# A change to a kernel

A Trainium2 kernel in Tile. Each change is traced through the code before it is run; then its result is given, and at the end why.

## The inputs

From the reference program:

~~~python
D_MODEL = 1024
BATCH = 1
SEQ = 512
DEPTH = 2
GRID_W = 64
CTX_LEN = 256
N_MIXERS = 2
N_ATTN_LAYERS = (DEPTH + N_MIXERS - 1) // N_MIXERS
N_RET_LAYERS = DEPTH // N_MIXERS
HEAD_DIM = 64
N_HEADS = D_MODEL // HEAD_DIM
N_KV_HEADS = N_HEADS // 4
GQA_GROUP = N_HEADS // N_KV_HEADS
WINDOW = 128
ATTN_BLOCK = 128
ATTN_PROJ = (N_HEADS + 2 * N_KV_HEADS) * HEAD_DIM
RET_HEADS = D_MODEL // 256
RET_QK_DIM = D_MODEL // RET_HEADS
RET_V_DIM = 2 * D_MODEL // RET_HEADS
RET_VWIDTH = 2 * D_MODEL
RET_CHUNK = 128
RET_PROJ = 2 * D_MODEL + 2 * RET_VWIDTH
D_FF = -(-8 * D_MODEL // (3 * 256)) * 256
ROPE_BASE = 10000.0
EPS = 1e-6
NEG_INF = -1e30
kernel_name = 'hybrid_swa_sink_retention_dit'
_drawn_inputs = setup_inputs
def setup_inputs(seed: int = 0) -> dict:
    key = jax.random.key(seed)
    ks = jax.random.split(key, 19)
    f32 = jnp.float32
    def nrm(k, shape, scale):
        return jax.random.normal(k, shape, f32) * scale
    gamma = 1.0 - 2.0 ** (-5.0 - np.arange(RET_HEADS))
    decay_init = jnp.asarray(np.log(gamma / (1.0 - gamma)), dtype=f32)
    return {
        'x': nrm(ks[0], (BATCH, SEQ, D_MODEL), 1.0),
        'c': nrm(ks[1], (BATCH, D_MODEL), 1.0),
        'ctx': nrm(ks[2], (BATCH, CTX_LEN, D_MODEL), 1.0),
        'c_ctx': nrm(ks[3], (D_MODEL,), 1.0),
        'ada_w': nrm(ks[4], (DEPTH, D_MODEL, 6 * D_MODEL), 0.5 * D_MODEL ** -0.5),
        'ada_b': nrm(ks[5], (DEPTH, 6 * D_MODEL), 0.02),
        'norm1_g': 1.0 + nrm(ks[6], (DEPTH, D_MODEL), 0.02),
        'norm2_g': 1.0 + nrm(ks[7], (DEPTH, D_MODEL), 0.02),
        'ffn_w_in': nrm(ks[8], (DEPTH, D_MODEL, 2 * D_FF), D_MODEL ** -0.5),
        'ffn_w_out': nrm(ks[9], (DEPTH, D_FF, D_MODEL), D_FF ** -0.5),
        'attn_w_qkv': nrm(ks[10], (N_ATTN_LAYERS, D_MODEL, ATTN_PROJ), D_MODEL ** -0.5),
        'attn_q_norm': 1.0 + nrm(ks[11], (N_ATTN_LAYERS, HEAD_DIM), 0.02),
        'attn_k_norm': 1.0 + nrm(ks[12], (N_ATTN_LAYERS, HEAD_DIM), 0.02),
        'attn_sink': nrm(ks[13], (N_ATTN_LAYERS, N_HEADS), 0.5),
        'attn_w_o': nrm(ks[14], (N_ATTN_LAYERS, N_HEADS * HEAD_DIM, D_MODEL), (N_HEADS * HEAD_DIM) ** -0.5),
        'ret_w_qkvg': nrm(ks[15], (N_RET_LAYERS, D_MODEL, RET_PROJ), D_MODEL ** -0.5),
        'ret_decay_logit': decay_init[None, None, :] + nrm(ks[16], (N_RET_LAYERS, 2, RET_HEADS), 0.01),
        'ret_gn_g': 1.0 + nrm(ks[17], (N_RET_LAYERS, RET_VWIDTH), 0.02),
        'ret_w_o': nrm(ks[18], (N_RET_LAYERS, RET_VWIDTH, D_MODEL), RET_VWIDTH ** -0.5),
    }
def setup_inputs(seed=0):
    import zlib
    import numpy as np
    out = dict(_drawn_inputs(seed))
    spreads = {}
    factors = {'norm1_g': 7.681,
     'norm2_g': 6.412,
     'attn_q_norm': 8.0,
     'attn_k_norm': 8.0,
     'attn_sink': 8.0,
     'ret_gn_g': 8.0}
    for name, (base, spread) in spreads.items():
        noise = np.random.default_rng([zlib.crc32(name.encode()), seed]).standard_normal(out[name].shape)
        drawn = base * np.exp(spread * noise) if base else spread * noise
        out[name] = jnp.asarray(drawn.astype(out[name].dtype))
    for name, factor in factors.items():
        out[name] = (out[name] * factor).astype(out[name].dtype)
    return out
~~~

## The kernel

This version passes the check below. Parts that the changes do not touch are left out, as marked.

~~~python
import math
from contextlib import ExitStack
import concourse.bass as bass
import concourse.tile as tile
from concourse import mybir
from concourse._compat import with_exitstack
F32 = mybir.dt.float32
F32R = mybir.dt.float32r
BF16 = mybir.dt.bfloat16
AF = mybir.ActivationFunctionType
ALU = mybir.AluOpType
P = 128
# ... lines 13 to 42 left out
def dit_kernel(ctx, tc, xT, cT, crow, small, consts, masks, tabs0, tabs1, jtab, adaQ, adaN, adaT, wst, out):
    nc = tc.nc
    mult, add, sub = ALU.mult, ALU.add, ALU.subtract
# ... lines 46 to 50 left out
    rp = ctx.enter_context(tc.tile_pool(name="rp", bufs=1, reuse_waits="tile"))
    psJ = ctx.enter_context(tc.tile_pool(name="psJ", bufs=1, reuse_waits="tile", space=PSUM))
    def T(pool, cols, tag, bufs, dt=F32):
        return pool.tile([P, cols], dt, tag=tag, bufs=bufs, name=tag)
    def pj(n=512):
# ... lines 56 to 75 left out
    def after(ins, others):
        for o in others:
            tc.add_manual_dep(ins.ins, o.ins.name, order, reason="table set turn")
# ... lines 79 to 83 left out
        ins = nc.scalar.activation(*args, **kw)
# ... lines 85 to 88 left out
        ins = nc.scalar.activation(out_, in_, AF.Silu)
# ... lines 90 to 96 left out
    def w_raw(pool=None, bufs=2):
        raw = T(pool or rp, 1024, "wraw", bufs)
        nc.sync.dma_start(raw, wst[wpos[0]])
        wpos[0] += 1
        return raw
    def w_parts(pool, own=2):
        bufs = own
# ... lines 104 to 109 left out
    def next_w(pool, own=2, raw=None, behind=(), low=()):
        raw = raw or w_raw()
        hi, lo = w_parts(pool, own)
        after(nc.scalar.copy(hi, raw), behind)
        after(nc.vector.tensor_tensor(lo, raw, hi, op=sub), low)
# ... lines 115 to 118 left out
        after(nc.tensor.matmul(o, whi, xhi, start=first, stop=False), behind)
# ... lines 120 to 125 left out
        for k in range(KT):
            for w, o in zip(ws, os):
                ins = mm3(o, (w[0][:, k * P:(k + 1) * P], w[1][:, k * P:(k + 1) * P]), hs[k], k == 0, k == KT - 1)
            if k == at and between:
                between([ins])
    def split(t, hi, lo):
        nc.scalar.copy(hi, t)
        return nc.vector.tensor_tensor(lo, t, hi, op=sub)
    def load_stream(s, first=0, end=KT):
        res = []
        if s == 0:
            for k in range(KT):
                t = T(rp, 512, "res", 12)
                nc.sync.dma_start(t, xT[:, k, :])
                res.append(t)
        else:
            for k in range(first, end, 2):
                t = T(rp, 512, "res", 12)
                nc.sync.dma_start(t.rearrange("p (a n) -> p a n", a=2), cT[:, k:k + 2, :])
                res += [t[:, 0:SC], t[:, SC:2 * SC]]
        return res
    def t_sq(n):
        return T(rp, 512, "sq", 2)[:, :n]
    def t_hn(n):
        return T(rp, 512, "hn", 2)[:, :n]
    def t_y(s):
        return T(rp, NTOK[s], f"y{s}", 1)
    def neg_half_rstd(y, z, tot, count):
        first = lnexp(y, tot, AF.Ln, scale=1.0 / count, bias=eps)
        lnexp(y, y, AF.Exp, scale=-0.5)
        square = nc.scalar.activation(z, y, AF.Square, scale=0.5 / math.sqrt(count))
        nc.vector.scalar_tensor_tensor(z, tot, count * EPS, z, add, mult)
        nc.vector.scalar_tensor_tensor(y, z, -0.75, y, add, mult)
        return first, square
    ssq = [None, None]
    def add_square(s, k, t, c=slice(None), eng=nc.vector, tmp=t_sq, fresh=True):
        if k == 0:
            if fresh:
                ssq[s] = t_y(s)
            return nc.scalar.activation(ssq[s][:, c], t[:, c], AF.Square)
        sq = tmp(NTOK[s])[:, c]
        ins = nc.scalar.activation(sq, t[:, c], AF.Square)
        eng.tensor_tensor(ssq[s][:, c], ssq[s][:, c], sq, op=add)
        return ins
    def rms(s, c=slice(None), bank=pj, behind=()):
        y = ssq[s][:, c]
        n = y.shape[1]
        tot = bank()[:, :n]
        after(nc.tensor.matmul(tot, ones, y, start=True, stop=True), behind)
        return neg_half_rstd(y, t_sq(n), tot, D)
    hpool = [None]
    def t_h(s):
        return T(hpool[0], 512, ("h", "hc")[s], (16, 8)[s], F32R)
    def off_grid(pool, cols):
        nc.gpsimd.memset(T(pool, cols, "off%d" % cols, 1), 0.0)
    def h_tiles(s):
        hi = t_h(s)
        if s == 0:
            return hi, t_h(s)
        return hi[:, 0:SC], hi[:, SC:2 * SC]
    def modulate(l, s, which, k, res, h, c=slice(None), t=None, behind=()):
        y = ssq[s][:, c]
        if t is None:
            t = t_hn(y.shape[1])
        after(nc.vector.scalar_tensor_tensor(t, res[k][:, c], acol[l, s, which][:, k:k + 1], y, mult, mult), behind)
        hi, lo = h[0][:, c], h[1][:, c]
        b = mods[l, s][:, 3 * which, k:k + 1]
        nc.scalar.activation(hi, t, AF.Identity, bias=b)
        return nc.vector.scalar_tensor_tensor(lo, t, b, hi, add, sub)
    def norm_mod(l, s, which, res):
        h = []
        for k in range(KT):
            h.append(h_tiles(s))
            last = modulate(l, s, which, k, res, h[k])
        return h, last
    def gated_add(s, l, part, d, o, res):
        return nc.vector.scalar_tensor_tensor(res[d], o, mods[l, s][:, part, d:d + 1], res[d], mult, add)
    def cond_rows(pool):
        cr = T(pool, 2048, "crow", 1)
        nc.sync.dma_start(cr, crow.broadcast_to([P, 2048]))
# ... lines 206 to 214 stand in the diff
        for s in streams:
            junk = T(rp, 1024, "y0", 1, BF16) if l else T(room, 1024, "junk", 1, BF16)
            tiled.append(nc.vector.tensor_tensor_reduce(junk, w, cr[:, s * 1024:(s + 1) * 1024], 1.0,
                                                 sm_t[:, C_ADAB + l * 48 + j:C_ADAB + l * 48 + j + 1], mult, add,
                                                        mods[l, s][:, part, d:d + 1]))
            after(tiled[-1], behind)
    A = ExitStack()
    psA = A.enter_context(tc.tile_pool(name="psA", bufs=1, reuse_waits="tile", space=PSUM))
    hpool[0] = A.enter_context(tc.tile_pool(name="hA", bufs=1, reuse_waits="tile", side="right"))
    pT = lambda: T(psA, 512, "pT", 2)
    pO = lambda: T(psA, 512, "pO", 1)
    def cond_columns(pool):
        t = T(pool, 256, "ccol", 1).rearrange("p (k c) -> p k c", c=32)
        nc.vector.memset(t, 0.0)
        silu(t[:, :, 0:2], sm_t[:, C_C:C_C + 16].rearrange("p (k s) -> p k s", s=2))
        return t
    ccol = cond_columns(hpool[0])
    ln_exp_turn()
    def unit_load(u):
        w = []
        for kk in range(4):
            w.append(T(st_p, 1024, "adan", 8))
            nc.sync.dma_start(w[kk], adaN[u, kk])
        return [t[:, a * 512:(a + 1) * 512] for t in w for a in range(2)]
    def ada_unit(u, w, bank=pT, ccol=ccol):
        part, d0 = u // 2, u % 2 * 4
        o = bank()[:, 0:P]
        for k in range(KT):
            for j in range(4):
                nc.tensor.matmul(o[32 * j:32 * j + 32, :], ccol[:, k, :], w[k][:, j * P:(j + 1) * P],
                                 start=k == 0, stop=k == KT - 1)
        rows = t_sq(P)
        nc.scalar.copy(rows, o)
        def finish():
            t = bank()[:, 0:P]
            nc.tensor.transpose(t, rows, ident)
            tv = t.rearrange("p (j c) -> p c j", c=32)
            for s in range(2):
                nc.vector.tensor_tensor(mods[0, s][:, part, d0:d0 + 4], tv[:, s, :],
                                        sm_t[:, C_ADAB + 4 * u:C_ADAB + 4 * u + 4], op=add)
        return finish
    def ada_quarter_load(q):
        w = [T(st_p, 1024, "adan", 8) for _ in range(4)]
        for i in (2, 3, 0, 1):
            nc.sync.dma_start(w[i], adaQ[q, i // 2, i % 2])
        return w
    def quarter_product(o, w, part):
        for k2 in range(4):
            for j in range(4):
                k = 2 * k2 + j // 2
                c0 = (k % 4) * 256 + j % 2 * P
                nc.tensor.matmul(o[32 * j:32 * j + 32, part * P:(part + 1) * P], ccol[:, k, :],
                                 w[2 * part + k // 4][:, c0:c0 + P], start=k2 == 0, stop=k2 == 3)
    def quarter_columns(q, t, s, parts=(0, 1)):
        tv = t.rearrange("p (f h d c) -> p c h f d", f=2, h=2, d=2)
        bias = sm_t[:, C_ADAB:C_ADAB + 16].rearrange("p (f d) -> p f d", f=2)[:, :, 2 * q:2 * q + 2]
        f = slice(parts[0], parts[-1] + 1)
        col = mods[0, s][:, f, 2 * q:2 * q + 2]
        nc.vector.tensor_tensor(col, tv[:, s, 0, f], bias[:, f], op=add)
        nc.vector.tensor_tensor(col, tv[:, s, 1, f], col, op=add)
        if 1 in parts:
            fold_gain(0, s, 0, 2 * q, 2 * q + 2)
    def ada_quarter(q, w, copy, scale_fill, shift_fill, middle=None):
        o, t = pT()[:, 0:256], pT()[:, 0:256]
        scales, shifts = (T(st_p, P, "rows", 2) for _ in range(2))
        quarter_product(o, w, 1)
        copy(scales, o[:, P:])
        scale_fill()
        nc.tensor.transpose(t[:, P:], scales, ident)
        quarter_columns(q, t, 0, (1,))
        if middle:
            middle()
        quarter_product(o, w, 0)
        nc.scalar.copy(shifts, o[:, 0:P])
        shift_fill()
        nc.tensor.transpose(t[:, 0:P], shifts, ident)
        return lambda: quarter_columns(q, t, 0, (0,)), lambda: quarter_columns(q, t, 1)
    AK = ExitStack()
    akv = AK.enter_context(tc.tile_pool(name="akv", bufs=1, reuse_waits="tile"))
    psS = ExitStack()
# ... lines 295 to 297 left out
    h, raw = [[], []], []
# ... lines 299 to 302 left out
    def raw_cols(i, c):
        return raw[i][:, c] if i < 2 else raw[i][c.start // 512][:, c.start % 512:c.start % 512 + c.stop - c.start]
# ... lines 305 to 308 left out
    def low(i, c):
# ... lines 310 to 313 left out
    raw = [T(rp, 1024, "wraw", 2) for _ in range(2)]
    raw += [key_room(), key_room()]
# ... lines 316 to 384 left out
    def values(s, q, tiles=None):
# ... lines 386 to 399 left out
    def key_room_w(raw=None, behind=()):
        if raw is None:
            raw = w_raw()
            raw = raw[:, 0:512], raw[:, 512:1024]
        hi, lo = [], []
        for c in range(2):
            hi.append(T(akv, 512, "k", 8, F32R))
            lo.append(T(akv, 512, "k", 8, F32R))
            after(nc.scalar.copy(hi[c], raw[c]), behind)
            nc.vector.tensor_tensor(lo[c], raw[c], hi[c], op=sub)
# ... lines 410 to 439 left out
    with tc.manual_schedule(engines={mybir.EngineType.PE, mybir.EngineType.DVE, mybir.EngineType.Activation}):
# ... lines 441 to 452 left out
        hidden0(0, 0, 1, between=(lambda: low(0, quarters[0]), lambda: low(1, quarters[0])), shifts=c0)
# ... lines 454 to 456 left out
        low(2, HEAD)
# ... lines 458 to 462 left out
        hidden0(0, 2, 3, between=(lambda: low(0, quarters[1]), lambda: low(1, quarters[1])), shifts=c0, at=1)
        c1()
        high(2, BACK)
        low(2, BACK)
# ... lines 467 to 469 left out
        low(0, quarters[2])
        low(1, quarters[2])
# ... lines 472 to 481 left out
        low(3, HEAD)
        keys(0, 2)
        hidden0(1, 0, 1)
        low(0, quarters[3])
        low(1, quarters[3])
# ... lines 487 to 497 left out
        low(3, BACK)
# ... lines 499 to 541 left out
    def make_q(j, w=None, raw=None, behind=()):
        w = w or cut(next_w(None, 0, raw, behind, behind))
# ... lines 544 to 711 left out
    for piece in make_q(1, raw=q_raw[1], behind=[key_last[1]]):
# ... lines 713 to 716 left out
    streams = []
    def load_streams():
        context = load_stream(1)
        streams.extend(((0, load_stream(0)), (1, context)))
# ... lines 721 to 739 left out
    def last_room_w():
        raw, lo = w_raw(), T(akv, 1024, "rope0", 1, F32R)
        hi = [T(akv, 512, "k", 8, F32R) for _ in range(2)]
        for c in range(2):
            cs = slice(512 * c, 512 * c + 512)
            after(nc.scalar.copy(hi[c], raw[:, cs]), copied[-1:])
            nc.vector.tensor_tensor(lo[:, cs], raw[:, cs], hi[c], op=sub)
        return [(hi[k // 4][:, k % 4 * P:k % 4 * P + P], lo[:, k * P:k * P + P]) for k in range(KT)]
    def out_part(s, d, k0, k1, bank=pj):
# ... lines 749 to 754 left out
        ins = gated_add(s, 0, 2, d, begun[s, d], streams[s][1])
        add_square(s, d, streams[s][1][d])
# ... lines 757 to 830 left out
    (_, xr), (_, cres) = streams
# ... lines 832 to 854 left out
    psF = F.enter_context(tc.tile_pool(name="psF", bufs=1, reuse_waits="tile", space=PSUM))
    Q = ExitStack()
    hq = Q.enter_context(tc.tile_pool(name="hq", bufs=1, reuse_waits="tile", side="right"))
    fp = F.enter_context(tc.tile_pool(name="fp", bufs=1, reuse_waits="tile"))
# ... lines 859 to 914 left out
        rounded[0] = nc.scalar.copy(a[:, c], t)
        return nc.vector.tensor_tensor(a[:, c.start + WIDE:c.stop + WIDE], t, a[:, c], op=sub)
    def project_half(w, i, tag):
        o = bank(tag)
        project(w, [A[k, i] for k in range(KT)], o)
        return o
    def gate_half(w, i):
        t = t_hn(384)
        silu(t, project_half(w, i, "X"))
        return t
    def plain(w, ts=()):
        a = new_act()
        ts = [*ts, *(gate_half(w[0], i) for i in range(len(ts), 2))]
        for i in range(2):
            finish_half(a, i, ts[i], project_half(w[1], i, "Y"))
        return a
    def first_two(w, w1):
        a, ts = new_act(), []
        for i in range(2):
            X, Y = bank("X"), bank("Y")
            project_pair(w, [A[k, i] for k in range(KT)], (X, Y), None if i else context_shape)
            t = t_sq(384)
            silu(t, X)
            finish_half(a, i, t, Y)
            if i == 0:
                ts.append(gate_half(w1[0], 0))
                w1.append(spare_w(context_scaled[3:4], context_scaled[3:4]))
        return a, plain(w1, ts)
    def raw_turn():
        raws[0] += 1
        return w_raw(None if raws[0] % 3 else fp, 2 if raws[0] % 3 else 1)
    def ada_next(behind):
        if ada_q and f >= ADA_FROM:
            ada_tile(*ada_q.pop(0), cr, [behind], fp)
    last_product, copies, rounded, copied_up = [None], [], [None], []
    def seven(middle=None):
        g, u = raw_turn(), raw_turn()
        l_, r_ = slice(0, 512), slice(512, 1024)
        b11 = w_parts(fp, 1)
        after(nc.scalar.copy(b11[0], g), copied_up if f == PLAIN + 1 else [])
        nc.vector.tensor_tensor(b11[1], g, b11[0], op=sub)
        t1 = T(fp, 512, "bhi", 1, F32R), T(fp, 512, "blo", 1, F32R)
        nc.vector.tensor_tensor(g[:, l_], u[:, l_], g[:, l_], op=sub)
        split(g[:, l_], *t1)
        nc.vector.tensor_tensor(g[:, l_], u[:, r_], g[:, l_], op=sub)
        nc.vector.tensor_tensor(g[:, r_], g[:, r_], g[:, l_], op=sub)
        b24 = w_parts(fp, 1)
        high = nc.scalar.copy(b24[0], g)
        half = nc.vector.tensor_tensor(b24[1], g, b24[0], op=sub)
        if middle:
            for ins in thirds:
                after(ins, [high])
            middle()
        nc.vector.tensor_tensor(u[:, l_], u[:, r_], u[:, l_], op=sub)
        b3 = w_parts(fp, 1)
        third = nc.scalar.copy(b3[0], u)
        nc.vector.tensor_tensor(b3[1], u, b3[0], op=sub)
        if cr:
            ada_next(half)
        X, Y, Z = bank("X"), bank("Y"), bank("Z")
        c11, c12, c22, c21 = t_hn(384), t_hn(384), t_sq(384), t_sq(384)
        a = new_act()
        product(Y, operand["11"], b11, 0, True)
        ins = [nc.scalar.copy(c11, Y)]
        after(rounded[0], ins)
        after(third, ins)
        product(X, operand["12"], b11, 512, True)
        nc.vector.tensor_tensor(c11, c11, X, op=add)
        silu(c11, c11)
        product(Y, operand[2], b24, 0, False)
        copies[:] = [nc.scalar.copy(c12, Y)]
        product(Z, operand[1], t1, 0, True)
        copies.append(nc.scalar.copy(c21, Z))
        product(Y, operand[3], b3, 0, False)
        copied_up[:] = [nc.scalar.copy(c22, Y)]
        nc.vector.tensor_tensor(c22, c22, c21, op=add)
        product(Z, operand[4], b3, 512, False)
        nc.vector.tensor_tensor(c12, c12, Z, op=add)
        finish_half(a, 0, c12, c11)
        last_product[0] = product(Y, operand["22"], b24, 512, False)
# ... lines 995 to 1004 stand in the diff
        for c in range(2):
            hi, lo = (T(ep, 768, "aq", 8, F32R)[:, 0:512] for _ in range(2))
            src = raw[:, 512 * c:512 * c + 512]
            after(nc.scalar.copy(hi, src), copies[:1])
            nc.vector.tensor_tensor(lo, src, hi, op=sub)
            w[0].append(hi)
            w[1].append(lo)
        copies.pop(0)
        return w
    def out_products(o, wd, c0, acts, c, step, behind=(), ks=None):
        gsz = len(acts)
        for k in ks or range(gsz):
            a, b = divmod(c0 + k * step, 512)
            ws = [x[a][:, b:b + P] if isinstance(x, list) else x[:, c0 + k * step:c0 + k * step + P] for x in wd]
            mm3(o, ws, (acts[k][:, c], acts[k][:, c.start + WIDE:c.stop + WIDE]), k == 0, k == gsz - 1,
                () if k else behind)
    def output(acts):
        nd = 1024 // (len(acts) * P)
        w = []
        for d in range(KT):
            if len(w) * nd <= d:
                w.append(next_w(fp, 1, raw_turn()))
            for s, res, c in streams:
                o = bank("Z")[:, 0:SC] if s else pj()
                out_products(o, w[d // nd], d % nd * P, acts, c, nd * P)
                ins = gated_add(s, 0, 5, d, o, res)
                if cr and s == 0 and d % 2:
                    ada_next(ins)
    def last_output(acts):
        w, added, begun = [], [], []
        def sum_up(s, d, o, res, part, fresh):
            added.append(nc.vector.scalar_tensor_tensor(res[d][:, part], o, mods[0, s][:, 5, d:d + 1],
                                                        res[d][:, part], mult, add))
            add_square(s, d, res[d], part, eng=nc.gpsimd if s else nc.vector, fresh=fresh)
        for s, res, c, part in ((0, xr, HALVES[0], HALVES[0]), (1, cres, slice(SX, WIDE), slice(0, SC)),
                                (0, xr, HALVES[1], HALVES[1])):
            for d in range(KT):
# ... lines 1042 to 1047 stand in the diff
                else:
                    begun.append(o)
                    out_products(o, w[0], d * P, acts, c, 2 * P, last_product, range(3))
                    if not d:
                        continue
# ... lines 1053 to 1060 stand in the diff
                    rms(0, HALVES[0], lambda: bank("X"))
                elif d == 2 and c.start and not s:
                    rms(1, bank=lambda: bank("Y"))
    def unit(u):
        w = [T(hq, 768, "aq", 20)[:, 0:512] for _ in range(KT - 4 * (u == 11))]
        if u == 11:
            more = T(fp, 2048, "crow", 1)
            w += [more[:, i * 512:(i + 1) * 512] for i in range(4)]
# ... lines 1069 to 1075 stand in the diff
    wsel[0] = 0
    raws = [0]
    cr = None
    w01 = [next_w(fp, 1)]
    latent_shape(w01)
    first = first_two(w01, [next_w(fp, 1, low=shaped[-1])])
    columns = cond_columns(hq)
    ends = [unit(10), unit(11)]
    token_sums()
    f, prev = 0, None
    for gsz in FFN_GROUPS:
        acts = []
        for i in range(gsz):
            if f < PLAIN:
                acts.append(first[f])
                if f == 1:
                    ends.pop(0)()
            else:
                a, end = seven(last_sum if f == PLAIN else None)
                acts.append(a)
                if f == PLAIN:
                    ends.pop(0)()
                    cr = cond_rows(fp)
                if i or f == PLAIN + 2:
                    ada_next(end)
            if i == 0 and prev is not None:
# ... lines 1102 to 1107 stand in the diff
    hpool[0] = H.enter_context(tc.tile_pool(name="hR", bufs=1, reuse_waits="tile", side="right"))
    wsel[0] = 2
    last_output(prev)
    F.close()
    E.close()
    for l, s, w in ((1, 0, 0), (1, 1, 0), (1, 0, 1)):
        fold_gain(l, s, w)
    wsel[0] = 0
    R = ExitStack()
    hS = H.enter_context(tc.tile_pool(name="hS", bufs=1, reuse_waits="tile", side="right"))
    psR = R.enter_context(tc.tile_pool(name="psR", bufs=1, reuse_waits="tile", space=PSUM))
    qw = R.enter_context(tc.tile_pool(name="qw", bufs=1, reuse_waits="tile"))
    qa = R.enter_context(tc.tile_pool(name="qa", bufs=1, reuse_waits="tile"))
    qp = R.enter_context(tc.tile_pool(name="qp", bufs=1, reuse_waits="tile"))
    W4 = lambda n: T(psR, 512, n, 2)
    h_sum = [(T(hS, 512, "sA", 16, F32R), T(hS, 512, "sA", 16, F32R)) for _ in range(KT)]
    h_first = [T(hpool[0], 512, "aq", 12, F32R) for _ in range(4)]
    h_rest = [(T(hpool[0], 512, "aq", 12, F32R), T(hpool[0], 512, "aq", 12, F32R)) for _ in range(4)]
    chunk_base = wpos[0]
    def chunk(i, own=False):
        raw = T(qw, 1024, "wx", 4) if own else T(rp, 1024, "wraw", 2)
        nc.sync.dma_start(raw, wst[i])
        return raw
    def split_chunk(raw, behind=(), low=()):
        hi, lo = w_parts(qp)
        after(nc.scalar.copy(hi, raw), behind)
        last_split[0] = nc.vector.tensor_tensor(lo, raw, hi, op=sub)
        after(last_split[0], low)
        return hi, lo
    last_split, hm = [None], []
    def t_qk(dt=F32R):
        return T(hpool[0], 512, "qk", 8, dt)
    def operands(first, sums):
        def of(n):
            if isinstance(n, int):
                return lambda k: [a[:, HALVES[n % 2 if n < 3 else n == 3]] for a in sums[2 * k + (n in (2, 3))]]
            return lambda k: first(4 * (n[1] == "2") + k, int(n[0]) - 1)
        return of
    def token_sums(hm, part, sh2, sums, behind=()):
        q1, q2 = HALVES
        shift = mods[1, 0][:, part]
        nc.vector.tensor_tensor(sh2[:, 0:4], shift[:, 0:4], shift[:, 4:8], op=add)
        for k in range(4):
            t1, t2 = hm[k], hm[k + 4]
            after(nc.vector.scalar_tensor_tensor(t2[:, q2], t1[:, q2], sh2[:, k:k + 1], t2[:, q2], add, add), behind)
            nc.vector.tensor_tensor(t1[:, q2], t1[:, q1], t1[:, q2], op=sub)
            nc.vector.scalar_tensor_tensor(t1[:, q1], t2[:, q2], shift[:, k:k + 1], t1[:, q1], sub, sub)
            nc.vector.scalar_tensor_tensor(t2[:, q1], t2[:, q1], shift[:, k + 4:k + 5], t1[:, q1], add, sub)
            for i, t in enumerate((t2, t1)):
                last = split(t, *sums[2 * k + i])
        return last
    def first_quarters(k, half):
        if k < 4:
            return h_first[k][:, 0:SC], h_first[k][:, SC:2 * SC]
        return [a[:, HALVES[half]] for a in h_rest[k - 4]]
    quarter_of = operands(first_quarters, h_sum)
    def latent_norm(ks, half, behind=()):
        b, y, c = mods[1, 0], ssq[0], HALVES[half]
        for k in ks:
            if not half:
                hm.append(t_qk(F32))
            t = hm[k][:, c]
            after(nc.vector.scalar_tensor_tensor(t, xr[k][:, c], acol[1, 0, 0][:, k:k + 1], y[:, c], mult, mult), behind)
            if k < 4 and half:
                continue
            hi, lo = first_quarters(k, half)
            nc.scalar.activation(hi, t, AF.Identity, bias=b[:, 0, k:k + 1])
            nc.vector.scalar_tensor_tensor(lo, t, b[:, 0, k:k + 1], hi, add, sub)
    h_ctx = []
    def context_norm():
        h, last = norm_mod(1, 1, 0, cres)
        h_ctx.extend(h)
        return last
    def context_half(i):
        return lambda k: h_ctx[4 * i + k]
    def product_q(o, a, w, first):
        for k in range(4):
            xhi, xlo = a(k)
            for e in range(2):
                ws = slice(k * 256 + e * P, k * 256 + e * P + P)
# ... lines 1188 to 1191 left out
    def product_v(os, a, w, first, tiles=(0, 1)):
# ... lines 1193 to 1242 left out
        ins = product_v(Y, quarter_of("11"), w, True, (0,))
# ... lines 1244 to 1256 left out
    b11, Yv, vt, ins = values_first(b11)
    rms(0, HALVES[1], bank=pj, behind=[ins])
    for hd in range(RH):
# ... lines 1260 to 1347 left out
        for ins in [] if hd else late:
# ... lines 1349 to 1458 left out
        def turned(c):
            for e, (hi, lo) in enumerate(yt):
# ... lines 1461 to 1463 left out
                low = nc.vector.scalar_tensor_tensor(lo[:, c], t, gn, hi[:, c], mult, sub)
            return high, low
# ... lines 1466 to 1506 left out
        def first_weights(room, behind=(), low=()):
            raw = w_raw()
            hi, lo = room()
            ahead.append((hi, lo))
            after(nc.scalar.copy(hi, raw), behind)
            after(nc.vector.tensor_tensor(lo, raw, hi, op=sub), low)
# ... lines 1513 to 1542 left out
        scaled.append(rms(0, HALVES[0], behind=behind)[1])
# ... lines 1544 to 1547 left out
    psF = F.enter_context(tc.tile_pool(name="psF", bufs=1, reuse_waits="tile", space=PSUM))
    fa = F.enter_context(tc.tile_pool(name="fa", bufs=1, reuse_waits="tile"))
    fp = F.enter_context(tc.tile_pool(name="fp", bufs=1, reuse_waits="tile"))
# ... lines 1551 to 1563 left out
        muls.append(nc.vector.tensor_tensor(t, t, uo, op=mult))
# ... lines 1565 to 1580 left out
    def seven(added, behind=()):
# ... lines 1582 to 1586 left out
        after(nc.vector.tensor_tensor(b11[1], g, b11[0], op=sub), behind)
        split(u[:, 512:1024], *b22)
        sums = quarter_sums(g, u)
        if added:
            after(sums[0], muls[-1:])
            after(sums[1], added[:1])
        for (hi, lo), t, i in ((b14, g, 1), (b32, u, 2)):
            after(nc.scalar.copy(hi, t), finished[-1:] if added else [])
            after(nc.vector.tensor_tensor(lo, t, hi, op=sub), added[i:i + 1])
        X, Y, Z = (T(psF, 512, n, 2)[:, 0:SC] for n in "XYZ")
# ... lines 1597 to 1619 left out
    def output(acts, final):
# ... lines 1621 to 1623 left out
        for d in range(KT):
# ... lines 1625 to 1631 left out
            added.append(gated_add(0, 1, 5, d, o, xr))
# ... lines 1633 to 1635 left out
    f, prev, added = 0, None, []
    for gsz in FFN_GROUPS:
        acts = []
        for i in range(gsz):
            if f < 2:
                acts.append(first[f])
            elif f == 2:
                w = [next_w(fp, behind=scaled), next_w(fp, behind=done[-1:], low=done[-1:])]
                token_sums(hm, 3, sh2, sA, done[7:8])
                acts.append(plain(w))
            else:
                acts.append(seven(added if f == 3 else [], finished[-1:] + added[2:3] if f == 4 else []))
# ... lines 1648 to 1776 left out
~~~

## The check

Each version is built for the chip and then run in the instruction-level simulator with its race detector on. The run must end, and the outputs must be finite and agree with the reference within bounds. A version can fail by a data race, a semaphore race, a deadlock, NaN or inf, wrong values, a read of memory that it has not written, or a refusal by the build. The simulator fills memory that was never written with NaN and refuses most reads of bytes that still belong to an earlier tile. Tile gives a tile its slot at its first write; tiles of one tag take their slots in the order in which the code first writes them, while other ready work may be reordered; a deadlock over slots is found when the kernel is built.

## Change 1, to the kernel above

~~~diff
--- before.py
+++ after.py
@@ -206,9 +206,10 @@
         for i in range(2):
             silu(cr[:, i * 1024:(i + 1) * 1024], cr[:, i * 1024:(i + 1) * 1024])
         return cr
-    tiled = []
+    tiled, tile_streams = [], []
     def ada_tile(l, part, d, streams, cr, behind, room, w=None):
         j = part * 8 + d
+        tile_streams.append(streams)
         if w is None:
             w = T(room, 1024, "adaw", 1 if l else 3)
         (nc.gpsimd if l else nc.sync).dma_start(w, adaT[l, j])
@@ -995,10 +996,12 @@
         silu(c21, Y)
         return a, finish_half(a, 1, c22, c21)
     streams = ((0, xr, slice(0, SX)), (1, cres, slice(SX, WIDE)))
+    spared = []
     def spare_w(behind=(), low=()):
         raw, w = w_raw(), (T(fp, 1024, "wraw", 1, F32R), T(fp, 1024, "adaw", 1, F32R))
         after(nc.scalar.copy(w[0], raw), behind)
-        after(nc.vector.tensor_tensor(w[1], raw, w[0], op=sub), low)
+        spared[:] = [nc.vector.tensor_tensor(w[1], raw, w[0], op=sub)]
+        after(spared[0], low)
         return w
     def token_room_w():
         raw, w = raw_turn(), ([], [])
@@ -1042,6 +1045,9 @@
                 if len(w) * 2 <= d:
                     w.append((token_room_w, token_room_w, lambda: next_w(fp, 1, raw_turn()),
                               lambda: spare_w(added[1:2]))[len(w)]())
+                    if len(w) == 4:
+                        for ins in last_tile:
+                            after(ins, spared)
                 o = bank("Z")[:, 0:SC] if d % 2 else pj(SC)
                 if s or c.start or d > 1:
                     out_products(o, w[d // 2], d % 2 * P, acts, c, 2 * P, last_product)
@@ -1053,8 +1059,6 @@
                     for i, p in enumerate(begun):
                         out_products(p, w[0], i * P, acts, c, 2 * P, ks=(3,))
                     sum_up(s, 0, begun[0], res, part, True)
-                    for ins in tiled[-2:]:
-                        after(ins, added)
                 sum_up(s, d, o, res, part, s == 1 or c.start == 0)
                 if s and d == 2:
                     ln_exp_turn()
@@ -1069,7 +1073,7 @@
         for k in range(KT):
             nc.sync.dma_start(w[k], adaN[u, k // 2][:, k % 2 * 512:k % 2 * 512 + 512])
         return ada_unit(u, w, pj, columns)
-    ada_q = []
+    ada_q, last_tile = [], []
     for i in range(2 * KT):
         ada_q += [(1, 2 + (2 * i + e) // KT, (2 * i + e) % KT, (0,)) for e in range(2)]
         ada_q.append((1, i // KT, i % KT, (0, 1)))
@@ -1102,6 +1106,7 @@
                 output(prev)
             f += 1
         prev = acts
+    last_tile += tiled[-len(tile_streams[-1]):]
     assert not ada_q
     Q.close()
     H = ExitStack()
~~~

### Trace

1. The hunks in order.
 - Hunk 1 adds the Python list `tile_streams`; each `ada_tile` call appends its `streams` argument. No memory is touched.
 - Hunk 2 adds the list `spared`. `spare_w` stores its VectorE subtraction there and still applies `low`. The tiles are unchanged: `T(fp, 1024, "wraw", 1, F32R)` and `T(fp, 1024, "adaw", 1, F32R)`.
 - Hunk 3, in `last_output`, gives each instruction of `last_tile` a manual edge to `spared` once the fourth weight pair exists.
 - Hunk 4 removes the edge from `tiled[-2:]` to `added`.
 - Hunk 5 creates `last_tile` beside `ada_q`.
 - Hunk 6 fills `last_tile` from the end of `tiled`, after the group loop.
 - No shape, bank, pool size or tag is added, so no space sum is needed.

2. Which instructions does `last_tile` hold? The queue is built for `i` in 0..15. The first trip adds `(1, 2, 0, (0,))`, `(1, 2, 1, (0,))`, `(1, 0, 0, (0, 1))`. At `i = 8` it adds `(1, 4, 0, (0,))`, `(1, 4, 1, (0,))`, `(1, 1, 0, (0, 1))`. At `i = 15` it adds parts 5 with `d` 6 and 7, and then `(1, 1, 7, (0, 1))`. That is 48 entries, popped from the front. `assert not ada_q` says all have been popped before `last_output(prev)`. The last call therefore has `streams == (0, 1)`, and `tiled[-len(tile_streams[-1]):]` is `tiled[-2:]`. These are the same two `tensor_tensor_reduce` instructions that the removed lines named. The name `streams` inside `ada_tile` is the parameter, so the later rebinding of the outer `streams` does not matter. The list is extended in place before `last_output` runs, so the closure sees two entries.

3. Which buffer do these two read? `ada_next` calls `ada_tile(*ada_q.pop(0), cr, [behind], fp)` with no `w`, so `w = T(room, 1024, "adaw", 1 if l else 3)` is taken with `room = fp` and `l = 1`. That is tag `adaw` in pool `fp`, one slot. The GpSimd-issued `dma_start(w, adaT[l, j])` writes it, and both reductions read it as their first tensor input. Their junk output is `T(rp, 1024, "y0", 1, BF16)`, tag `y0` in `rp`, also one slot.

4. When does `spare_w` run, and is `spared` the right instruction? Its first call is in `first_two`, long before the last tile; `spared[:]` is overwritten by each later call. In `last_output` the weight makers are indexed by `len(w)`: `token_room_w` at `d = 0`, `token_room_w` at `d = 2`, `next_w` at `d = 4`, and `lambda: spare_w(added[1:2])` at `d = 6` of the first pass. The test `if len(w) * 2 <= d` is then `6 <= 6`. After the append `len(w)` is 4 and the new block runs. In later passes `4 * 2 <= d` is false for `d` up to 7, so the block runs exactly once. At that moment `spared` holds the subtraction that writes `w[1]`, the new `adaw` tile. The list `spared` is defined before `spare_w` and is neither empty nor undefined here.

5. Which way does the new edge point? `after(ins, others)` calls `tc.add_manual_dep(ins.ins, o.ins.name, order, ...)`. Its uses fix the meaning: `after(nc.scalar.copy(w[0], raw), behind)` holds the copy until `behind`, and `after(tiled[-1], behind)` holds the reduction behind the FFN instruction passed in. So `after(ins, spared)` with `ins` in `last_tile` holds both reductions of the last ada tile until the `spare_w` subtraction. An edge to an instruction traced later is no novelty in itself: the removed lines held the same reductions behind `added`, also traced later. The definition of `order` is left out, but every kind of edge here orders the two instructions.

6. Can the subtraction precede the reductions? Its output is `T(fp, 1024, "adaw", 1, F32R)`, the same pool, tag and single slot as the last ada tile. Tiles of one tag are first written in code order, so the last ada tile takes the slot at its DMA, and the `spare_w` tile takes it only after that tile is released. A release depends on all accessors of the tile, and those are the DMA and the two reductions. So the subtraction waits for both reductions by the slot. By step 5 both reductions wait for the subtraction. The cycle is two edges long:
 - reduction → (manual edge) waits for `nc.vector.tensor_tensor(w[1], raw, w[0], op=sub)`;
 - that subtraction → (slot `adaw`, `bufs` 1) waits for the reduction.

7. Could the slot be a different one, so that the cycle opens? The dtype differs, F32 against F32R, but the tag is the key and slots are shared by tag. Both tiles come from the `fp` pool of the FFN phase in force: `spare_w` and `ada_next` both name `fp`, and the second `fp` binding comes after `F.close()`, which follows `last_output`. The count of 1 is given at both sites. Could the subtraction take the slot before the last ada tile? That would break the code order of first writes within the tag. The `low` list is empty and adds nothing. The cycle stays closed.

8. Was the earlier edge free of this? The old lines ran at the moment when `added` held the first `gated_add`-like instruction, `scalar_tensor_tensor(res[0]...)` of the first pass. That instruction writes `res` and reads a PSUM bank and `mods[0, s]`; nothing shown ties it to the `adaw` slot. It uses weight pair `w[0]` from `token_room_w`, whose tiles are in `ep` with tag `aq`. So reductions behind `added[0]`, then the subtraction behind the reductions, was a chain without a loop. The change moved the target from an instruction before the slot's reuse to the very instruction that reuses the slot.

9. The `y0` slot gives a second loop to check. `sum_up(0, 0, ...)` calls `add_square` with `fresh=True`, and `ssq[0] = t_y(0)` is a new `y0` tile in `rp`, one slot. Its first writer is the ScalarE `Square`, which must wait for the junk tiles of the last reductions. These now wait for the `d = 6` subtraction, whose high half is copied on ScalarE behind `added[1:2]`. `Square` of `d = 0` stands earlier in the code than that copy. If ScalarE kept code order here it would form another cycle; the scheduler may reorder ready work, so this one is only possible. It does not alter the finding of step 6.

10. The remaining places. Removing the old edge takes away an ordering hint only; the reductions' data and slot dependencies are tracked by the framework, so no race follows. `after(spared[0], low)` passes the same instruction as before. `spared` and `tile_streams` hold no device state. No new operand reaches an engine, so no legality question arises.

11. Weighing. The cycle of step 6 is certain on every schedule, since each edge is fixed by the code: one is manual, the other is the release of a single-slot tag. The loop of step 9 is only possible. A slot deadlock is found while the kernel is built, before any value, race or unwritten read can be met. The forecast is a deadlock.

Verdict before the run: it deadlocks (chance of passing: 3 in 100).

### Result

The version deadlocked.

~~~text
DeadlockException: Deadlock detected!
Tile adaw_9208 (needed by I-9210, InstTensorTensor from kernel.py::1003) is waiting for a slot of tag 'adaw' (without tag= or offset=, a tile's tag is its name) of pool 'fp' (bufs=1); all of that tag's slots are held by adaw_9068.
Tile sq_9162 (needed by I-9163, InstActivation from kernel.py::167) is waiting for a slot of tag 'sq' (without tag= or offset=, a tile's tag is its name) of pool 'rp' (bufs=2); all of that tag's slots are held by sq_9118, sq_9145.
Tile wraw_9710 (needed by I-9711, InstDMACopy from kernel.py::1134) is waiting for a slot of tag 'wraw' (without tag= or offset=, a tile's tag is its name) of pool 'rp' (bufs=2); all of that tag's slots are held by wraw_9205, wraw_9704.
Tile pj_9389 (needed by I-9390, InstMatmult from kernel.py::119) is waiting for a slot of tag 'pj' (without tag= or offset=, a tile's tag is its name) of pool 'psJ' (bufs=2); all of that tag's slots are held by pj_9211, pj_9355.
Tile Z_9404 (needed by I-9405, InstMatmult from kernel.py::119) is waiting for a slot of tag 'Z' (without tag= or offset=, a tile's tag is its name) of pool 'psF' (bufs=2); all of that tag's slots are held by Z_9228, Z_9372.
If the tiles on a line above must be live at the same time, raise bufs= for their tag or give some of them another tag.
  line 1777, in kernel: with tile.TileContext(nc) as tc:
~~~

## Trying a fix

Step 6 found this: I-9210 at line 1003, the `spare_w` subtraction, needs `adaw_9208` while `adaw_9068`, the last ada tile, holds the one slot. The held reductions can follow something in `spare_w` that precedes that slot's reuse; its high copy qualifies, since `adaw` is untouched there.

~~~diff
--- before.py
+++ after.py
@@ -1000,7 +1000,7 @@
     def spare_w(behind=(), low=()):
         raw, w = w_raw(), (T(fp, 1024, "wraw", 1, F32R), T(fp, 1024, "adaw", 1, F32R))
-        after(nc.scalar.copy(w[0], raw), behind)
-        spared[:] = [nc.vector.tensor_tensor(w[1], raw, w[0], op=sub)]
-        after(spared[0], low)
+        spared[:] = [nc.scalar.copy(w[0], raw)]
+        after(spared[0], behind)
+        after(nc.vector.tensor_tensor(w[1], raw, w[0], op=sub), low)
         return w
     def token_room_w():
~~~

The chain becomes copy, reductions, release of `adaw`, subtraction. The copy waits for `added[1]`, its raw chunk and the `fp` slot `wraw`, none of which needs the reductions. The first `Square` still waits on `y0`, so the copy must be scheduled ahead of it. The message lists no wait for the copy's output and names banks only from `pj_9211` on, which suggests that this already happens. No tile or space is added; a hidden ordering fault is the remaining risk. Chance of passing: 87 in 100.

The patched version passed the check.

The pass confirms that holding the two reductions behind the `spare_w` high copy opens the `adaw` cycle; the patched version was not run on a chip. The patch cures the fault for the check. It keeps the tie to `spare_w` but gives up waiting for the subtraction, which the slot forbids. An edge straight to `added[1:2]` would be another place to mend; it was not tried. That the copy already ran in the failing build stays an inference.

## Why change 1 failed

The rule is the single-slot tag in the code together with Tile's release after all accessors: an accessor of the old tile cannot wait for the first write of the next one. Before the change, the reductions waited for `added[0]`, an instruction of the first pass that nothing shown ties to that slot. The slot then ordered the subtraction after them without a return.

On a chip. The build stops while the instructions are being ordered, so no program exists and nothing reaches a chip.

The trace in hindsight. Step 6 decided it, and step 7 closed the escape through another slot or dtype. Both hold. Recounted: 48 queue entries, last one `(1, 1, 7, (0, 1))`, two reductions, `spare_w` at `d = 6`, one entry in `added` at the old edge.

The left-out meaning of `order` was bridged in step 5 by an assumption; the result bears it out. Step 9's second loop, through the `y0` slot and ScalarE order, was called only possible. The message lists no `y0` tile as waiting, so it decides nothing there. The patched version has the same shape: the `Square` of `d = 0` needs the slot that the reductions' junk tiles use, and these reductions wait for the ScalarE copy that stands later in the code. It was built and passed, so ScalarE is not bound to code order here and that loop does not close.

To carry over. When a manual edge makes an accessor of a tile wait for a later instruction, check whether that instruction writes a later tile that needs the same slot, or must itself follow such a write. If so, the slot release and the edge form a cycle. With one slot in the tag, the next tile of the tag is already such a tile.
